# A change to a kernel

A Trainium2 kernel in Tile for eight cores. Each change is traced through the code before it is run; then its result is given, and at the end why.

## The reference

~~~python
import math
import jax, jax.numpy as jnp
from jax import lax
import numpy as np
D_MODEL = 1024
BATCH = 1
SEQ = 256
DEPTH = 2
MLA_HEADS = 8
MLA_NOPE = 64
MLA_ROPE = 32
MLA_QK = MLA_NOPE + MLA_ROPE
MLA_V = 64
Q_LORA = 384
KV_LORA = 256
ROPE_THETA = 10000.0
Q_BLOCK = 128
MLA_WIDTH = MLA_HEADS * MLA_V
HG_HEADS = 4
HG_DK = 128
HG_DV = 128
HG_CHUNK = 32
HG_KW = HG_HEADS * HG_DK
HG_WIDTH = HG_HEADS * HG_DV
D_FF = -(-8 * D_MODEL // (3 * 256)) * 256
NORM_EPS = 1e-6
IN_SPLITS = (Q_LORA, KV_LORA, MLA_ROPE, HG_KW, HG_KW, HG_WIDTH, HG_WIDTH, D_MODEL, D_MODEL)
D_IN = sum(IN_SPLITS)
kernel_name = "hybrid_mla_hgrn2_gated_merge"
def rms_norm(x, g):
    xf = x.astype(jnp.float32)
    y = xf * lax.rsqrt(jnp.mean(xf * xf, axis=-1, keepdims=True) + NORM_EPS)
    return (y * g.astype(jnp.float32)).astype(x.dtype)
def rope_tables(seq):
    pos = jnp.arange(seq, dtype=jnp.float32)
    inv_freq = 1.0 / (ROPE_THETA ** (jnp.arange(0, MLA_ROPE, 2, dtype=jnp.float32) / MLA_ROPE))
    ang = pos[:, None] * inv_freq[None, :]
    return jnp.cos(ang), jnp.sin(ang)
def apply_rope(x, cos, sin):
    half = x.shape[-1] // 2
    xf = x.astype(jnp.float32)
    x1, x2 = xf[..., :half], xf[..., half:]
    return jnp.concatenate([x1 * cos - x2 * sin, x1 * sin + x2 * cos], axis=-1).astype(x.dtype)
def mla_mixer(c_q, c_kv, k_pe, norm_cq, w_uq, norm_ckv, w_ukv, q_norm, k_norm, cos, sin):
    B, T, _ = c_q.shape
    q = (rms_norm(c_q, norm_cq) @ w_uq).reshape(B, T, MLA_HEADS, MLA_QK)
    kv = (rms_norm(c_kv, norm_ckv) @ w_ukv).reshape(B, T, MLA_HEADS, MLA_NOPE + MLA_V)
    k_nope, v = kv[..., :MLA_NOPE], kv[..., MLA_NOPE:]
    k = jnp.concatenate([k_nope, jnp.broadcast_to(k_pe[:, :, None, :], (B, T, MLA_HEADS, MLA_ROPE))], axis=-1)
    q = rms_norm(q, q_norm)
    k = rms_norm(k, k_norm)
    c, s = cos[:, None, :], sin[:, None, :]
    q = jnp.concatenate([q[..., :MLA_NOPE], apply_rope(q[..., MLA_NOPE:], c, s)], axis=-1)
    k = jnp.concatenate([k[..., :MLA_NOPE], apply_rope(k[..., MLA_NOPE:], c, s)], axis=-1)
    scale = MLA_QK ** -0.5
    outs = []
    for blk in range(T // Q_BLOCK):
        s0 = blk * Q_BLOCK
        s1 = s0 + Q_BLOCK
        qb, kb, vb = q[:, s0:s1], k[:, :s1], v[:, :s1]
        logits = jnp.einsum('bqhd,bkhd->bhqk', qb, kb).astype(jnp.float32) * scale
        mask = (s0 + jnp.arange(Q_BLOCK))[:, None] >= jnp.arange(s1)[None, :]
        logits = jnp.where(mask, logits, -jnp.inf)
        p = jax.nn.softmax(logits, axis=-1).astype(v.dtype)
        outs.append(jnp.einsum('bhqk,bkhd->bqhd', p, vb))
    return jnp.concatenate(outs, axis=1).reshape(B, T, MLA_WIDTH)
def hgrn2_mixer(q, f_logit, i, g, lb, out_norm):
    B, T, _ = q.shape
    N, C = T // HG_CHUNK, HG_CHUNK
    lbf = lb.astype(jnp.float32)
    log_f = jnp.logaddexp(jnp.log(lbf), jnp.log1p(-lbf) + jax.nn.log_sigmoid(f_logit.astype(jnp.float32)))
    k = -jnp.expm1(log_f)
    def to_chunks(a, d):
        return a.astype(jnp.float32).reshape(B, N, C, HG_HEADS, d).transpose(1, 0, 3, 2, 4)
    qc = to_chunks(q, HG_DK)
    kc = to_chunks(k, HG_DK)
    vc = to_chunks(i, HG_DV)
    bc = jnp.cumsum(to_chunks(log_f, HG_DK), axis=3)
    causal = jnp.arange(C)[:, None] >= jnp.arange(C)[None, :]
    def step(S, inp):
        qx, kx, vx, bx = inp
        b_last = bx[:, :, -1:, :]
        o_inter = jnp.einsum('bhck,bhkv->bhcv', qx * jnp.exp(bx), S)
        diff = bx[:, :, :, None, :] - bx[:, :, None, :, :]
        decay = jnp.exp(jnp.where(causal[:, :, None], diff, -jnp.inf))
        A = jnp.einsum('bhtk,bhsk,bhtsk->bhts', qx, kx, decay)
        o_intra = jnp.einsum('bhts,bhsv->bhtv', A, vx)
        S_new = jnp.exp(b_last[:, :, 0, :])[..., None] * S + jnp.einsum('bhsk,bhsv->bhkv', kx * jnp.exp(b_last - bx), vx)
        return S_new, o_inter + o_intra
    S0 = jnp.zeros((B, HG_HEADS, HG_DK, HG_DV), jnp.float32)
    _, o = lax.scan(step, S0, (qc, kc, vc, bc))
    o = o.transpose(1, 0, 3, 2, 4).reshape(B, T, HG_HEADS, HG_DV).astype(q.dtype)
    o = rms_norm(o, out_norm) * jax.nn.silu(g.reshape(B, T, HG_HEADS, HG_DV))
    return o.reshape(B, T, HG_WIDTH)
def setup_float32(seed: int = 0) -> dict:
    key = jax.random.key(0)
    ks = jax.random.split(key, 20)
    def w(k, shape, fan_in):
        return jax.random.normal(k, shape, jnp.float32) * fan_in ** -0.5
    def gain(k, shape):
        return 1.0 + 0.02 * jax.random.normal(k, shape, jnp.float32)
    L = DEPTH
    return {
        "x": jax.random.normal(ks[0], (BATCH, SEQ, D_MODEL), jnp.float32),
        "norm_mix": gain(ks[1], (L, D_MODEL)),
        "w_in": w(ks[2], (L, D_MODEL, D_IN), D_MODEL),
        "mla_norm_cq": gain(ks[3], (L, Q_LORA)),
        "mla_w_uq": w(ks[4], (L, Q_LORA, MLA_HEADS * MLA_QK), Q_LORA),
        "mla_norm_ckv": gain(ks[5], (L, KV_LORA)),
        "mla_w_ukv": w(ks[6], (L, KV_LORA, MLA_HEADS * (MLA_NOPE + MLA_V)), KV_LORA),
        "mla_q_norm": gain(ks[7], (L, MLA_QK)),
        "mla_k_norm": gain(ks[8], (L, MLA_QK)),
        "hg_lb_logits": 0.5 * jax.random.normal(ks[9], (L, HG_KW), jnp.float32),
        "hg_out_norm": gain(ks[10], (L, HG_DV)),
        "w_proj_a": w(ks[11], (L, MLA_WIDTH, D_MODEL), MLA_WIDTH),
        "w_proj_b": w(ks[12], (L, HG_WIDTH, D_MODEL), HG_WIDTH),
        "w_out": w(ks[13], (L, D_MODEL, D_MODEL), D_MODEL),
        "norm_ffn": gain(ks[14], (L, D_MODEL)),
        "w_gate": w(ks[15], (L, D_MODEL, D_FF), D_MODEL),
        "w_up": w(ks[16], (L, D_MODEL, D_FF), D_MODEL),
        "w_down": w(ks[17], (L, D_FF, D_MODEL), D_FF),
    }
def reference_float32(x, norm_mix, w_in, mla_norm_cq, mla_w_uq, mla_norm_ckv, mla_w_ukv, mla_q_norm, mla_k_norm,
              hg_lb_logits, hg_out_norm, w_proj_a, w_proj_b, w_out, norm_ffn, w_gate, w_up, w_down):
    T = x.shape[1]
    cos, sin = rope_tables(T)
    p = jax.nn.softmax(hg_lb_logits.astype(jnp.float32), axis=0)
    lower_bounds = jnp.maximum(jnp.cumsum(p, axis=0) - p[0:1], 0.0)
    offsets = [int(o) for o in np.cumsum(IN_SPLITS)[:-1]]
    for l in range(DEPTH):
        h = rms_norm(x, norm_mix[l])
        z = h @ w_in[l]
        c_q, c_kv, k_pe, hq, hf, hi, hg, g_a, g_b = jnp.split(z, offsets, axis=-1)
        y_a = mla_mixer(c_q, c_kv, k_pe, mla_norm_cq[l], mla_w_uq[l], mla_norm_ckv[l], mla_w_ukv[l],
                        mla_q_norm[l], mla_k_norm[l], cos, sin) @ w_proj_a[l]
        y_b = hgrn2_mixer(hq, hf, hi, hg, lower_bounds[l], hg_out_norm[l]) @ w_proj_b[l]
        y = jax.nn.sigmoid(g_a) * y_a + jax.nn.sigmoid(g_b) * y_b
        x = x + y @ w_out[l]
        h = rms_norm(x, norm_ffn[l])
        x = x + (jax.nn.silu(h @ w_gate[l]) * (h @ w_up[l])) @ w_down[l]
    return x
_drawn_inputs = setup_float32
def setup_float32(seed=0):
    import zlib
    import numpy as np
    out = dict(_drawn_inputs(seed))
    spreads = {}
    factors = {'mla_norm_cq': 8.0,
     'mla_norm_ckv': 8.0,
     'mla_q_norm': 8.0,
     'mla_k_norm': 8.0,
     'hg_out_norm': 5.457}
    for name, (base, spread) in spreads.items():
        noise = np.random.default_rng([zlib.crc32(name.encode()), seed]).standard_normal(out[name].shape)
        drawn = base * np.exp(spread * noise) if base else spread * noise
        out[name] = __import__('jax').numpy.asarray(drawn.astype(out[name].dtype))
    for name, factor in factors.items():
        out[name] = (out[name] * factor).astype(out[name].dtype)
    return out
def setup_inputs():
    return {k: jnp.asarray(v).astype(jnp.bfloat16) for k, v in setup_float32(0).items()}
def reference(**inputs):
    out = reference_float32(**{k: v.astype(jnp.float32) for k, v in inputs.items()})
    return jax.tree.map(lambda v: v.astype(jnp.bfloat16), out)
~~~

## The kernel

This version passes the check below. Parts that the changes do not touch are left out, as marked.

~~~python
import numpy as np
import ml_dtypes
import concourse.bass as bass
from concourse import mybir
FP32 = mybir.dt.float32
BF16 = mybir.dt.bfloat16
FP16 = mybir.dt.float16
AF = mybir.ActivationFunctionType
OP = mybir.AluOpType
AX = mybir.AxisListType
ALL8 = ("core_a", "core_b", "hbm")
GROUPS = [list(range(8))]
T = 256
EPS = 1e-6
O_CKV, O_KPE, O_HQ, O_HF, O_HI, O_HG, O_GA, O_GB = 384, 640, 672, 1184, 1696, 2208, 2720, 3744
FF_CHUNKS = [(0, 128), (128, 128), (256, 96)]
def input_shard_spec():
    return {
        "mla_w_uq": (None, None, ALL8),
        "mla_w_ukv": (None, None, ALL8),
        "mla_norm_cq": (None, ALL8),
        "mla_norm_ckv": (None, ALL8),
# ... lines 23 to 63 left out
def kernel(tc, ins, outs):
    nc = tc.nc
    from contextlib import ExitStack
    with ExitStack() as es:
        sb = es.enter_context(tc.sbuf_pool(name="sb", bufs=1))
        ps = es.enter_context(tc.psum_pool(name="ps", bufs=1))
        _Kernel(tc, nc, ins, outs[0], sb, ps).run()
class _Plan:
    LAT = {"PE": 200, "DVE": 130, "ACT": 145, "POOL": 120, "SEND": 400, "DMA": 340, "W": 900, "W2": 900, "SP": 600}
    def __init__(self):
        self.tasks = []
        self.war = []
        self.wr = {}
        self.rd = {}
    def add(self, eng, dur, fn, r=(), w=(), fill=None):
        i = len(self.tasks)
        deps = {}
        def dep(j, soft):
            deps[j] = deps.get(j, True) and soft
        for k in r:
            if k in self.wr:
                dep(self.wr[k], False)
        war = []
        for k in w:
            if k in self.wr:
                dep(self.wr[k], False)
                war.append(self.wr[k])
            for j in self.rd.get(k, ()):
                dep(j, False)
                war.append(j)
        self.war.append(war)
# ... lines 95 to 102 left out
    def run(self):
# ... lines 104 to 109 left out
        for i in range(n - 1, -1, -1):
            eng, dur = self.tasks[i][:2]
            lp[i] = dur + max([lp[j] + self.lat(i, j) for j in succ[i]], default=0)
        left = [len(t[3]) for t in self.tasks]
        ready = [0.0] * n
# ... lines 115 to 120 left out
        while any(queue.values()):
# ... lines 122 to 136 left out
            for j in succ[i]:
                ready[j] = max(ready[j], t0 + dur + self.lat(i, j))
                left[j] -= 1
                if not left[j]:
# ... lines 141 to 144 left out
        after = {}
# ... lines 146 to 151 left out
        for _, i in order:
            self.tasks[i][2]()
            for _ in range(after.get(i, 0)):
                self.filler()
    def lat(self, i, j):
        a, b = self.tasks[i][0], self.tasks[j][0]
        return 0 if a == b == "PE" else self.LAT.get(a, 0)
def _dv(n, k=1):
    return 69 + 1.04 * n + 57 * (k - 1)
def _av(n, sb=0):
    return 51 + 0.833 * n + 43 * sb
class _Kernel:
    def __init__(self, tc, nc, ins, out, sb, ps):
        self.tc, self.nc, self.ins, self.out, self.sb, self.psp = tc, nc, ins, out, sb, ps
        self.plan = _Plan()
        self.tiles = {}
        self.bank = [ps.tile([128, 512], FP32, name=f"bank{i}") for i in range(8)]
        self.W = [dict(), dict()]
        self.anchor = None
        self.anchors = {}
    def T(self, name, shape, dt=FP32):
        if name not in self.tiles:
            self.tiles[name] = self.sb.tile(shape, dt, name=name)
        return self.tiles[name]
    def pe(self, dur, fn, r, w, fill=None):
        return self.plan.add("PE", dur, fn, r, w, fill)
    def filler(self, n=128):
        self.nc.tensor.matmul(self.bank[4][:, 0:n], lhsT=self.ones16[:, 0:128], rhs=self.ones16[:, 0:n], start=True, stop=True)
    def dv(self, dur, fn, r, w):
        return self.plan.add("DVE", dur, fn, r, w)
    def ac(self, dur, fn, r, w):
        return self.plan.add("ACT", dur, fn, r, w)
    def po(self, dur, fn, r, w):
        return self.plan.add("POOL", dur, fn, r, w)
    def tt(self, out, a, b, op=OP.mult):
        return self.nc.vector.tensor_tensor(out=out, in0=a, in1=b, op=op)
    def ts(self, out, a, s1, op0=OP.mult, s2=None, op1=None):
        if s2 is None:
            return self.nc.vector.tensor_scalar(out=out, in0=a, scalar1=s1, scalar2=None, op0=op0)
        return self.nc.vector.tensor_scalar(out=out, in0=a, scalar1=s1, scalar2=s2, op0=op0, op1=op1)
    def stt(self, out, a, s, b, op0=OP.mult, op1=OP.mult):
        return self.nc.vector.scalar_tensor_tensor(out=out, in0=a, scalar=s, in1=b, op0=op0, op1=op1)
    def act(self, out, in_, func, **kw):
        return self.nc.scalar.activation(out, in_, func, **kw)
    def mm(self, out, lhsT, rhs, start=True, stop=True, **kw):
        return self.nc.tensor.matmul(out, lhsT=lhsT, rhs=rhs, start=start, stop=stop, **kw)
    def rsqrt(self, out, in_):
        shp = list(in_.shape)
        n = int(np.prod(shp[1:]))
        mh = self.mh[:, 0:n]
        if len(shp) == 3:
            mh = mh.rearrange("p (a b) -> p a b", b=shp[2])
        self.nc.gpsimd.tensor_tensor(out=out, in0=in_, in1=mh, op=OP.pow)
# ... lines 205 to 209 left out
            def send(slot=slot, dst=dst, src=src, pat=pat, kind=kind):
                cc = st["cc"]
                inc = cc.remote_dma_broadcast_einops(dst, src, remote_sem=cc.sems[slot], **{kind: pat})
                cc.wait_inc(cc.sems[slot], inc, acquire=[dst])
# ... lines 214 to 218 left out
    def open_block(self):
        st = self.block = {"outs": [], "sent": []}
        def open_():
            st["cm"] = self.tc.collective(replica_groups=GROUPS, shared_outs=st["outs"], sems=len(st["outs"]))
            st["cc"] = st["cm"].__enter__()
        self.plan.add("POOL", 120, open_, [], ["cc"])
    def close_block(self):
        st = self.block
        self.plan.add("CLOSE", 0, lambda: st["cm"].__exit__(None, None, None), st["sent"], ["cc"])
    def wdma(self, ns, out, in_, key, eng=None):
        anchor = self.anchor
        def go():
            i = (eng or self.nc.sync).dma_start(out=out, in_=in_)
            if anchor is not None:
                self.tc.add_manual_dep(i.ins, self.anchors[anchor].ins.name,
                                       mybir.DependencyInfo(mybir.DependencyClass.Sync, mybir.DependencyReason.DATA),
                                       reason="weights after")
        if anchor is not None and ("sp:" + anchor) not in self.plan.wr:
            self.plan.add("SP", 0, lambda: None, ["an:" + anchor], ["sp:" + anchor])
        self.plan.add("W" if eng is None else "W2", max(ns, 420) if eng is None else 800, go, ["sp:" + anchor] if anchor is not None else [], [key])
    def mark(self, name, task_fn):
        def go():
            self.anchors[name] = task_fn()
        return go
    def wz(self, l, name, cols, n):
        t = self.T(f"wz_{name}{l}", [128, 8, n], BF16)
        for i, (dst, c, w) in enumerate(cols):
            self.wdma(8 * max(w, 31) * 1.425, t[:, :, dst:dst + w],
                      self.ins["w_in"][l, :, bass.ds(c, w)].rearrange("(k p) n -> p k n", p=128), f"w:{name}{l}.{i}")
        self.W[l][name] = (t, [f"w:{name}{l}.{i}" for i in range(len(cols))])
    def lat_weights(self, l):
        nc, ins = self.nc, self.ins
        self.wz(l, "lat", [(0, self.c48, 48), (48, self.c32 + O_CKV, 32), (80, self.c4 + O_KPE, 4)], 84)
        gb, gr = self.T(f"grb{l}", [84, 1], BF16), self.T(f"gr{l}", [84, 1])
        if l:
            nc.gpsimd.memset(gb[:], 1.0)
            self.wdma(20, gb[0:48, :], ins["mla_norm_cq"][l].unsqueeze(1), f"w:grb{l}.0")
            self.wdma(14, gb[48:80, :], ins["mla_norm_ckv"][l].unsqueeze(1), f"w:grb{l}.1")
        self.dv(69, lambda: nc.vector.tensor_copy(gr[:], gb[:]), [f"w:grb{l}.0", f"w:grb{l}.1"] + ([] if l else ["nmf"]), [f"gr{l}"])
    def q_weights(self, l):
        self.wz(l, "hf", [(0, self.h128 + O_HF, 128)], 128)
        self.wz(l, "hq", [(0, self.h128 + O_HQ, 128)], 128)
    def v_weights(self, l):
        self.wz(l, "hi", [(0, self.oth + O_HI, 64), (64, self.c64 + O_HI, 64)], 128)
        self.wz(l, "hg", [(0, self.c64 + O_HG, 64)], 64)
    def gate_weights(self, l):
        self.wz(l, "ga", [(0, self.c128 + O_GA, 128)], 128)
        self.wz(l, "gb", [(0, self.c128 + O_GB, 128)], 128)
# ... lines 267 to 281 left out
    def up_prep(self, l, after):
        nc = self.nc
        V, qn = nc.vector, self.T(f"qn{l}", [128, 2, 96], BF16)
        qf, gk, gkr = self.T(f"qf{l}", [128, 2, 96]), self.T(f"gk{l}", [96, 1]), self.T(f"gkr{l}", [1, 64])
        self.W[l]["gk"] = gk
        nc.gpsimd.memset(gk[:], 1.0)
        gt = self.T(f"gt{l}", [128, 2, 2, 2, 32])
        rt = self.rope
        self.dv(169, lambda: V.tensor_copy(qf[:], qn[:]), [f"w:qn{l}.0", f"w:qn{l}.1", after], [f"qf{l}"])
        gp = self.bank[7][0:64, 500:501]
        self.dv(70, lambda: self.tt(gkr[:], qf[0:1, 0, 0:64], qf[0:1, 1, 0:64]), [f"qf{l}"], [f"gkr{l}"])
        self.pe(40, lambda: self.mm(gp, gkr[:], self.onesf[0:1, :]), [f"gkr{l}"], ["b7"])
        self.dv(70, lambda: V.tensor_copy(gk[0:64, :], gp), ["b7"], [f"gk{l}"])
        for a in range(2):
            def gains(a=a):
                g = qf[:, a, 64:96].unsqueeze(1).unsqueeze(1).to_broadcast([128, 2, 2, 32])
                self.tt(gt[:, :, :, a, :], rt.rearrange("p j (s c) -> p j s c", s=2), g)
            self.dv(202, gains, [f"qf{l}", "w:ch"], [f"gcs{l}.{a}"])
# ... lines 300 to 325 left out
            def bounds():
                self.ts(hi[:], th[:], 0.25, OP.mult, 0.75, OP.add)
                self.ts(lo[:], th[:], -0.25, OP.mult, 0.25, OP.add)
            self.dv(140, bounds, ["lbth"], ["lb"])
    def proj_weights(self, l):
        ins = self.ins
        t = self.T(f"wab{l}", [128, 8, 128], BF16)
        self.wdma(728, t[64:128], ins["w_proj_b"][l].rearrange("(r p) n -> p r n", p=64), f"w:b{l}")
        self.wdma(728, t[0:64], ins["w_proj_a"][l].rearrange("(r p) n -> p r n", p=64), f"w:a{l}")
        self.W[l]["ab"] = t
        t = self.T(f"wo{l}", [128, 8, 128], BF16)
        self.wdma(1456, t[:], ins["w_out"][l].rearrange("(k p) n -> p k n", p=128), f"w:o{l}")
        self.W[l]["o"] = t
    def ffn_weights(self, l):
        ins = self.ins
        for nm, key in (("g", "w_gate"), ("up", "w_up")):
            t = self.T(f"w{nm}{l}", [128, 8, 352], BF16)
            self.wdma(2170, t[:], ins[key][l].rearrange("(k p) n -> p k n", p=128), f"w:{nm}{l}")
            self.W[l][nm] = t
        t = self.T(f"wd{l}", [128, 3, 1024], BF16)
        self.wdma(1590, t[:, 0:2, :], ins["w_down"][l, 0:256].rearrange("(k p) n -> p k n", p=128), f"w:d{l}.0")
        self.wdma(596, t[0:96, 2, :], ins["w_down"][l, 256:352], f"w:d{l}.1")
        self.W[l]["d"] = t
    def load(self):
        nc, ins = self.nc, self.ins
        ident, blob, kpe = _tables()
        x = ins["x"]
        act_q = nc.scalar
        self.xt = self.T("xt", [128, 2, 1024], BF16)
        nm8 = self.T("nm8", [8, 128], BF16)
        self.wdma(20, nm8[:], ins["norm_mix"][0].rearrange("(k p) -> k p", p=128), "w:nm8", act_q)
        gb = self.T("grb0", [84, 1], BF16)
        nc.gpsimd.memset(gb[:], 1.0)
        self.wdma(20, gb[0:48, :], ins["mla_norm_cq"][0].unsqueeze(1), "w:grb0.0", act_q)
        self.wdma(14, gb[48:80, :], ins["mla_norm_ckv"][0].unsqueeze(1), "w:grb0.1", act_q)
        qn = self.T("qn0", [128, 2, 96], BF16)
        self.wdma(137, qn[:, 0, :], ins["mla_q_norm"][0:1, :].to_broadcast([128, 96]), "w:qn0.0", act_q)
        self.wdma(137, qn[:, 1, :], ins["mla_k_norm"][0:1, :].to_broadcast([128, 96]), "w:qn0.1", act_q)
        self.cb = self.T("cb", [128, 128], BF16)
        self.wdma(100, self.cb[:], nc.inline_tensor(ident, name="tident")[:, :], "w:cb")
        for j in range(2):
            self.wdma(800, self.xt[:, j, :], x[0, j * 128:(j + 1) * 128, :], f"w:x{j}")
        pn = self.bank[7][:].bitcast(BF16)[:, 0:8]
        self.nmf = self.T("nmf", [128, 8])
        self.identb = self.cb[:, 0:128]
        self.pe(100, lambda: nc.tensor.transpose(pn, nm8[:], self.cb[0:8, 0:8]), ["w:nm8", "w:cb"], ["b7"], self.bank[7][:, 256:512])
        self.dv(73, lambda: nc.vector.tensor_copy(self.nmf[:], pn), ["b7"], ["nmf"])
        pid = nc.sync.partition_id()
        self.c48, self.c32, self.c4 = pid * 48, pid * 32, pid * 4
        self.c64, self.c128 = pid * 64, pid * 128
        self.h128 = (pid // 2) * 128
        self.oth = self.h128 + self.h128 + 64 - self.c64
        self.lat_weights(0)
        self.q_weights(0)
        bt = self.T("blob", [128, 609])
        self.wdma(820, bt[:], nc.inline_tensor(blob, name="tblob")[:, :], "w:ch")
        self.rope = bt[:, 0:128].rearrange("p (j c) -> p j c", j=2)
        self.idf = bt[:, 128:256]
        self.ident16 = bt[:].bitcast(FP16)[:, 512:640]
        self.hgm = bt[:].bitcast(FP16)[:, 640:1088].rearrange("p (l c) -> p l c", l=7)
        self.cneg = bt[:].bitcast(BF16)[:, 1088:1216]
        self.sel = bt[:].bitcast(BF16)[:, 1216:1218]
        self.kpe_t = nc.inline_tensor(kpe, name="tkpe")
    def load_after_lat(self, l):
        ins = self.ins
        self.anchor = f"lst{l}"
        if l == 0:
            self.v_weights(0)
            self.xown = self.T("xown", [128, 2, 128], BF16)
            self.wdma(364, self.xown[:], ins["x"][0, :, bass.ds(self.c128, 128)].rearrange("(j p) d -> p j d", p=128), "w:xown")
        self.gate_weights(l)
        self.small(l)
        self.proj_weights(l)
        self.ffn_weights(l)
        if l == 0:
            self.lat_weights(1)
    def load_in_ffn(self):
        self.anchor = "ffn0"
        self.q_weights(1)
        self.v_weights(1)
        self.up_weights(1)
    def consts(self):
        nc = self.nc
        nc.scalar.preload_act_table_set("exp_and_others")
        g = nc.gpsimd
        self.onesf = self.T("onesf", [8, 1])
        g.memset(self.onesf[:], 1.0)
        self.ones16 = self.T("ones16", [128, 256], FP16)
        g.memset(self.ones16[:], 1.0)
        self.onesb = self.T("onesb", [128, 1], BF16)
        g.memset(self.onesb[:], 1.0)
        self.mh = self.T("mh", [128, 8])
        g.memset(self.mh[:], -0.5)
        self.cmean = self.T("cmean", [128, 2])
        g.memset(self.cmean[:, 0:1], 1.0 / 384)
        g.memset(self.cmean[:, 1:2], 1.0 / 256)
        self.g8 = self.T("g8", [128, 2, 2, 4])
        g.memset(self.g8[:], 96 * EPS)
    def norm_cols(self, src, rk, nm, bsrc=None):
        T_ = self.T
        m, rc, em = self.T("m" + nm, [128, 2]), self.T("rc" + nm, [128, 2]), self.T("em" + nm, [128, 2])
        if bsrc is not None:
            self.dv(86, lambda: self.nc.vector.tensor_reduce(out=m[:], in_=bsrc[:].rearrange("p r c -> p c r"), op=OP.add, axis=AX.X),
                    rk, ["m" + nm])
        else:
            self.dv(70, lambda: self.ts(m[:], src, 1.0 / 1024, OP.mult, EPS, OP.add), rk, ["m" + nm])
        r16 = self.T("r16", [128, 2], FP16)
        self.po(664, lambda: self.rsqrt(r16[:], m[:]), ["m" + nm], ["r16"])
        self.po(664, lambda: self.rsqrt(rc[:], m[:]), ["m" + nm, "LST"], ["rc" + nm])
        self.dv(70, lambda: self.ts(em[:], m[:], EPS), ["m" + nm], ["em" + nm])
        return rc, m, em
    def norm_rows(self, rc, nm):
        r, r16 = self.T("r" + nm, [128, 256]), self.T("r16", [128, 2], FP16)
        pr = self.bank[7][:, 0:256]
        def bc():
            for j in range(2):
                self.mm(pr[:, j * 128:(j + 1) * 128], r16[:, j:j + 1].to_broadcast([128, 128]), self.ident16)
        self.pe(130, bc, ["r16", "w:ch"], ["b7"])
        self.ac(264, lambda: self.act(r[:], pr, AF.Copy), ["b7"], ["r" + nm])
        return r, pr
    def start(self):
        nc = self.nc
        ssq, junk = self.T("ssq0", [128, 2]), self.T("junk", [128, 1024], BF16)
        for _ in range(8):
            self.filler(256)
        xg, xlo = self.T("xg0", [128, 8, 256], FP16), self.T("xlo", [128, 8, 256], FP16)
        self.xlo = xlo
        slots = [(1, 0), (2, 0), (3, 0), (5, 0), (6, 0)]
        for k in range(8):
            b, c = slots[k % 5]
            pt = self.bank[b][:].bitcast(BF16)[:, 2 * c:2 * c + 256]
            key = f"b{b}"
            for j in range(2):
                self.pe(70, lambda k=k, j=j, pt=pt: nc.tensor.transpose(
                    pt[:, j * 128:(j + 1) * 128], self.xt[:, j, k * 128:(k + 1) * 128], self.identb),
                    [f"w:x{j}", "w:cb"], [key])
            self.ac(358, lambda k=k, pt=pt: self.act(xg[:, k, :], pt, AF.Copy, scale=self.nmf[:, k:k + 1]),
                    [key, "nmf"], [f"xg0.{k}"])
            self.dv(396, lambda k=k, pt=pt: self.stt(xlo[:, k, :], pt, self.nmf[:, k:k + 1], xg[:, k, :], OP.mult, OP.subtract),
                    [key, f"xg0.{k}"], [f"xlo.{k}"])
        for j in range(2):
            self.ac(1040, lambda j=j: self.act(junk[:], self.xt[:, j, :], AF.Square, accum_out=ssq[:, j:j + 1]),
                    [f"w:x{j}"] + (["xg0.7"] if j else []), [f"ssq0.{j}"])
        return xg
    def mixer(self, l, xg, nm):
        nc, W = self.nc, self.W[l]
        V, g = nc.vector, nc.gpsimd
        T, tt, ts, stt, act, mm = self.T, self.tt, self.ts, self.stt, self.act, self.mm
        pe, dv, ac, po_ = self.pe, self.dv, self.ac, self.po
        B = self.bank
        hi = slice(64, 128)
        H = [slice(0, 128), slice(128, 256)]
        hp = l == 0
        nl = 2 if hp else 1
        X0 = [f"xg0.{k}" for k in range(8)] if hp else ["XG" + nm + ".0"]
        X1 = [] if hp else ["XG" + nm + ".1"]
        XA = X0 + X1
        def wk(n):
            return W[n][1]
        def zmm(out, w, src, c=slice(0, 256)):
            for k in range(8):
                i = mm(out, w[:, k, :], src[:, k, c], k == 0, k == 7)
            return i
        zz = [B[0][0:84, 0:128], B[0 if hp else 1][0:84, 128:256]]
        z0 = B[0][0:84, 0:256]
        zk = ["b0", "b0" if hp else "b1"]
        wl = W["lat"][0]
        if hp:
            for k in range(8):
                pe(120, lambda k=k: mm(z0, wl[:, k, :], xg[:, k, :], k == 0, False), [f"xg0.{k}"] + wk("lat"), ["b0"])
            for k in range(8):
                pe(120, lambda k=k: mm(z0, wl[:, k, :], self.xlo[:, k, :], False, k == 7), [f"xlo.{k}"], ["b0"])
        else:
            for h in range(2):
                pe(530, lambda h=h: zmm(zz[h], wl, xg, H[h]), wk("lat") + (X0, X1)[h], [zk[h]], zz[h])
        lat = T(f"lat{l}", [84, nl, 256], FP16)
        lsq = T("lsq", [84, 256], BF16)
        lst = T(f"lst{l}", [128, 2, 2])
        gl = T(f"gr{l}", [84, 1])
        sm = B[7][:, 496:512]
        for h in range(2):
            if hp:
                ac(250, lambda h=h: act(lat[:, 0, H[h]], zz[h], AF.Copy, scale=gl[:]), [zk[h], f"gr{l}"], [f"lat.{h}"])
            else:
                dv(_dv(128, 2), lambda h=h: ts(lat[:, 0, H[h]], zz[h], gl[:]), [zk[h], f"gr{l}"], [f"lat.{h}"])
            if hp:
                dv(_dv(128, 2), lambda h=h: stt(lat[:, 1, H[h]], zz[h], gl[:], lat[:, 0, H[h]], OP.mult, OP.subtract),
                   [zk[h], f"lat.{h}"], [f"lat.{h}"])
            ac(_av(128), lambda h=h: act(lsq[:, H[h]], zz[h], AF.Square), [zk[h]], [f"lsq.{h}"])
            pe(30, lambda h=h: mm(sm[:, 2 * h:2 * h + 2], lsq[:, H[h]], self.sel[0:84, :]), [f"lsq.{h}", "w:ch"], ["b7"])
            go = lambda h=h: tt(lst[:, h], sm[:, 2 * h:2 * h + 2], self.cmean[:])
            dv(73, self.mark(f"lst{l}", go) if h else go, ["b7"], [f"lst.{h}"] + ([f"an:lst{l}"] if h else []))
        LAT = T(f"LAT{l}", [84, 8, nl, 256], FP16)
        LST = T(f"LST{l}", [128, 8, 4])
        ns = 956 if hp else 478
        self.exchange(f"L{l}", [
            ("LAT.0", LAT[:, :, :, H[0]], lat[:, :, H[0]], "R p a f -> S p R a f", "repeat", ["lat.0"], ns),
            ("LAT.1", LAT[:, :, :, H[1]], lat[:, :, H[1]], "R p a f -> S p R a f", "repeat", ["lat.1"], ns),
            ("LST", LST[:], lst[:].rearrange("p j c -> p (j c)"), "R p f -> S p R f", "repeat", ["lst.0", "lst.1"], 46)])
        self.load_after_lat(l)
        if l:
            self.up_prep(1, "lst.1")
        if hp:
            rcol, mcol, emcol = self.norm_cols(T("ssq0", [128, 2])[:], ["ssq0.0", "ssq0.1"], nm)
        else:
            rcol, mcol, emcol = self.norm_cols(None, ["ST" + nm], nm, T("ST" + nm, [128, 8, 2]))
        r, rp = self.norm_rows(rcol, nm)
        rk = "r" + nm
        z1, z2, z3, zi = B[2][:, 0:256], B[3][:, 0:256], B[5][:, 0:256], B[5][:, 256:512]
        pe(1050, lambda: zmm(z1, W["hf"][0], xg), XA + wk("hf"), ["b2"], z1)
        hfr, th = T("hfr", [128, 256]), T("thf", [128, 256])
        dv(335, lambda: tt(hfr[:], z1, r[:]), ["b2", rk], ["hfr"])
        ac(307, lambda: act(th[:], hfr[:], AF.Tanh, scale=0.5), ["hfr"], ["thf"])
        F = [T(f"F_{i}", [128, 256 >> i]) for i in range(8)]
        if l == 0:
            ac(264, lambda: act(F[0][:], th[:], AF.Copy, scale=0.5, bias=0.5), ["thf"], ["F0"])
        else:
            ac(307, lambda: act(F[0][:], th[:], AF.Identity, scale=self.lblo[:], bias=self.lbhi[:]), ["thf", "lb"], ["F0"])
        K0, KS = T("K0", [128, 256], FP16), T("KS", [128, 256], FP16)
        dv(335, lambda: stt(K0[:], F[0][:], 1.0, r[:], OP.subtract, OP.mult), ["F0", rk], ["K0"])
        pe(1050, lambda: zmm(z2, W["hq"][0], xg), XA + wk("hq"), ["b3"], z2)
        Q0, QP = T("Q0", [128, 256], FP16), T("QP", [128, 256], FP16)
        ac(264, lambda: act(Q0[:], z2, AF.Copy), ["b3"], ["Q0"])
        dv(335, lambda: tt(QP[:], z2, F[0][:]), ["b3", "F0"], ["QP"])
        VI = T("VI", [128, 2, 128], FP16)
        for j in range(2):
            def vmm(j=j):
                for k in range(8):
                    mm(zi[:, H[j]], xg[:, k, H[j]], W["hi"][0][:, k, :], k == 0, k == 7)
            pe(530, vmm, (X0, X1)[j] + X0[:1] + wk("hi") if not hp else XA + wk("hi"), ["b5"])
        ac(264, lambda: act(VI[:].rearrange("p j v -> p (j v)"), zi, AF.Copy), ["b5"], ["VI"])
        for i in range(7):
            def chain(i=i):
                fv = F[i][:].rearrange("p (b two) -> p b two", two=2)
                tt(F[i + 1][:], fv[:, :, 0], fv[:, :, 1])
            dv(_dv(128 >> i), chain, [f"F{i}"], [f"F{i + 1}"])
        po = B[3][:, 0:256]
        pd = B[1][:, 0:256].rearrange("p (d two c) -> p d two c", d=2, two=2)
        q0 = Q0[:].rearrange("p (d c two) -> p d two c", d=2, two=2)
        def diag():
            for par, Kp in ((0, K0), (1, KS)):
                for d in range(2):
                    mm(pd[:, d, par, :], Kp[:, H[d]], q0[:, d, par, :])
        Ad = T("Ad", [128, 2, 128], FP16)
        adv = Ad[:].rearrange("p d (c two) -> p d two c", two=2)
        f0 = F[0][:].rearrange("p (b two) -> p b two", two=2)
        kv0, ks0 = [t[:].rearrange("p (b two) -> p b two", two=2) for t in (K0, KS)]
        ac(200, lambda: act(ks0[:, :, 1], kv0[:, :, 1], AF.Copy), ["K0"], ["KS"])
        po_(411, lambda: g.tensor_tensor(out=ks0[:, :, 0], in0=kv0[:, :, 0], in1=f0[:, :, 1], op=OP.mult), ["K0", "F0"], ["KS"])
        pe(130, diag, ["K0", "KS", "Q0"], ["b1"])
        for d in range(2):
            dv(202, lambda d=d: tt(adv[:, d], pd[:, d], self.hgm[:, 0:2, :]), ["b1", "w:ch"], [f"Ad.{d}"])
        def odiag():
            for d in range(2):
                mm(po[:, H[d]], VI[:, d, :], Ad[:, d, :], d == 0, False, skip_group_check=True)
        pe(130, odiag, ["Ad.0", "Ad.1", "VI"], ["b3"])
        for lv in range(8):
            hs = 1 << lv
            qv = QP[:].rearrange("p (b two h) -> p b two h", two=2, h=hs)
            ov = po.rearrange("p (b two h) -> p b two h", two=2, h=hs)
            nb = 128 // (2 * hs) if lv < 7 else 1
            ak = f"b{2 - lv % 2}"
            A = B[2 - lv % 2][:, 0:128].rearrange("p (d c) -> p d c", d=2)
            Am = T(f"Am{lv % 4}", [128, 2, 64], FP16)
            amk = f"Am{lv % 4}"
            Kc, kk = KS, "KS"
            if lv == 0:
                pass
            elif lv < 6:
                def ma(A=A, Kc=Kc, qv=qv, nb=nb, hs=hs):
                    for d in range(2):
                        mm(A[:, d, :].rearrange("p (b h) -> p b h", h=hs), Kc[:, H[d]], qv[:, d * nb:(d + 1) * nb, 1, :])
                def mo(Am=Am, ov=ov, nb=nb, hs=hs):
                    for d in range(2):
                        mm(ov[:, d * nb:(d + 1) * nb, 1, :], VI[:, d, :], Am[:, d, :].rearrange("p (b h) -> p b h", h=hs),
                           False, False, skip_group_check=True)
                pe(70, ma, [kk, "QP"], [ak])
                dv(202, lambda A=A, Am=Am, lv=lv: tt(Am[:], A, self.hgm[:, lv + 1, :].unsqueeze(1).to_broadcast([128, 2, 64])),
                   [ak, "w:ch"], [amk])
                pe(70, mo, [amk, "VI"], ["b3"])
            elif lv == 6:
                def ma(A=A):
                    for d in range(2):
                        mm(A[0:64, d, :], KS[:, d * 128:d * 128 + 64], QP[:, d * 128 + 64:(d + 1) * 128])
                def mo(Am=Am):
                    for d in range(2):
                        mm(po[:, d * 128 + 64:(d + 1) * 128], VI[0:64, d, :], Am[0:64, d, :], False, False, skip_group_check=True)
                pe(70, ma, ["KS", "QP"], [ak])
                ac(158, lambda A=A, Am=Am: act(Am[0:64], A[0:64], AF.Copy), [ak], [amk])
                pe(70, mo, [amk, "VI"], ["b3"])
            else:
                Af, Amf = A.rearrange("p a b -> p (a b)"), Am[:].rearrange("p a b -> p (a b)")
                pe(60, lambda Af=Af: mm(Af, KS[:, 0:128], QP[:, 128:256]), ["KS", "QP"], [ak])
                ac(158, lambda Af=Af, Amf=Amf: act(Amf, Af, AF.Copy), [ak], [amk])
                pe(60, lambda Amf=Amf: mm(po[:, 128:256], VI[:, 0, :], Amf, False, True, skip_group_check=True), [amk, "VI"], ["b3"])
            if lv < 7:
                n2 = 256 // (2 * hs)
                fv = F[lv][:].rearrange("p (b two) -> p b two", two=2)
                dv(202, lambda qv=qv, fv=fv, n2=n2, hs=hs: tt(qv[:, :, 1, :], qv[:, :, 1, :], fv[:, :, 0:1].to_broadcast([128, n2, hs])),
                   [f"F{lv}"], ["QP"])
                if lv:
                    kv = KS[:].rearrange("p (b two h) -> p b two h", two=2, h=hs)
                    po_(355, lambda kv=kv, fv=fv, n2=n2, hs=hs: g.tensor_tensor(
                        out=kv[:, :, 0, :], in0=kv[:, :, 0, :], in1=fv[:, :, 1:2].to_broadcast([128, n2, hs]), op=OP.mult),
                        [f"F{lv}"], ["KS"])
        hgr, thg, G = T("hgr", [128, 256]), T("thg", [128, 256]), T("G", [128, 256])
        pe(800, lambda: zmm(z3[hi, :], W["hg"][0], xg), XA + wk("hg"), ["b5"], z3)
        dv(335, lambda: tt(hgr[hi], z3[hi, :], r[hi]), ["b5", rk], ["hgr"])
        ac(307, lambda: act(thg[hi], hgr[hi], AF.Tanh, scale=0.5), ["hgr"], ["thg"])
        dv(335, lambda: stt(G[hi], thg[hi], 1.0, hgr[hi], OP.add, OP.mult), ["thg", "hgr"], ["G"])
        osq, mo_, ro = T("osq", [128, 256], BF16), T("mo", [128, 2]), T("ro", [128, 2], FP16)
        pso = B[2][:, 0:2]
        ac(264, lambda: act(osq[:], po, AF.Square), ["b3"], ["osq"])
        def colsum():
            for j in range(2):
                mm(pso[:, j:j + 1], osq[:, H[j]], self.onesb[:])
        pe(30, colsum, ["osq"], ["b2"])
        dv(71, lambda: stt(mo_[:], pso, 1.0 / 128, emcol[:], OP.mult, OP.add), ["b2", "em" + nm], ["mo"])
        po_(664, lambda: self.rsqrt(ro[:], mo_[:]), ["mo"], ["ro"])
        dv(396, lambda: stt(G[hi], po[hi, :], W["on"][hi], G[hi]), ["b3", f"onf{l}", "G"], ["G"])
        pro = B[1][hi, 0:256]
        def bro():
            for j in range(2):
                mm(pro[:, H[j]], ro[:, j:j + 1].to_broadcast([128, 64]), self.ident16)
        pe(130, bro, ["ro"], ["b1"])
        yb = T(f"yb{l}", [128, 256], FP16)
        dv(335, lambda: tt(yb[hi], G[hi], pro), ["G", "b1"], ["yb"])
        if hp:
            self.own_x()
        UJ = [B[6][:, 0:256], B[0][:, 0:256]]
        ub = ["b6", "b0"]
        wu = W["u"][0]
        for j in range(2):
            def up(j=j):
                for a in range(nl):
                    for R in range(8):
                        n = 256 if a == 0 else 192
                        mm(UJ[j][:, 0:n], LAT[:, R, a, H[j]], wu[:, R, 0:n], a == 0 and R == 0, a == nl - 1 and R == 7)
            pe(900 * nl, up, [f"LAT.{j}"] + wk("u"), [ub[j]], UJ[j] if j == 0 else None)
        m6, w6, rc = T("m6", [128, 2, 6]), T("w6", [128, 2, 6]), T("rc", [128, 2, 2])
        m3 = T("m3", [128, 2, 2])
        def red():
            V.tensor_reduce(out=m3[:].rearrange("p j c -> p (j c)"), in_=LST[:].rearrange("p r c -> p c r"), op=OP.add, axis=AX.X)
            tt(m6[:, :, 0:3], m3[:, :, 0:1].to_broadcast([128, 2, 3]), emcol[:].unsqueeze(2).to_broadcast([128, 2, 3]), OP.add)
            tt(m6[:, :, 3:5], m3[:, :, 1:2].to_broadcast([128, 2, 2]), emcol[:].unsqueeze(2).to_broadcast([128, 2, 2]), OP.add)
        dv(500, red, ["LST", "em" + nm], ["m6"])
        dv(71, lambda: V.tensor_copy(m6[:, :, 5], mcol[:]), ["m" + nm], ["m6b"])
        po_(983, lambda: self.rsqrt(rc[:], m6[:, :, 0:4:3]), ["m6"], ["rc"])
        dv(110, lambda: V.reciprocal(w6[:], m6[:]), ["m6", "m6b"], ["w6"])
        SQ, g6 = T("SQ", [128, 2, 192]), T("g6", [128, 2, 2, 3])
        for j in range(2):
            ac(_av(192), lambda j=j: act(SQ[:, j], UJ[j][:, 0:192], AF.Square), [ub[j]], [f"SQ.{j}"])
            dv(269, lambda j=j: V.tensor_reduce(out=g6[:, j].rearrange("p a b -> p (a b)"),
                                                in_=SQ[:, j].rearrange("p (g e) -> p g e", e=32), op=OP.add, axis=AX.X),
               [f"SQ.{j}"], [f"g6.{j}"])
        g8, ms = self.g8, T("ms", [128, 2, 2])
        dv(82, lambda: tt(g8[:, :, :, 0:3], g6[:], w6[:].rearrange("p j (a b) -> p j a b", b=3)), ["g6.0", "g6.1", "w6"], ["g8"])
        dv(86, lambda: V.tensor_reduce(out=ms[:], in_=g8[:], op=OP.add, axis=AX.X), ["g8"], ["ms"])
        rq, rkk, qs, ks = T("rq", [128, 2]), T("rk", [128, 2]), T("qs", [128, 2]), T("ks", [128, 2, 2])
        po_(664, lambda: self.rsqrt(rkk[:], ms[:, :, 1]), ["ms"], ["rk"])
        po_(664, lambda: self.rsqrt(rq[:], ms[:, :, 0]), ["ms"], ["rq"])
        dv(71, lambda: stt(qs[:], rq[:], SQ96, rc[:, :, 0]), ["rq", "rc"], ["qs"])
        def kscale():
            tt(ks[:, :, 0], rkk[:], rc[:, :, 1])
            tt(ks[:, :, 1], rkk[:], rcol[:])
        dv(142, kscale, ["rk", "rc", "rc" + nm], ["ks"])
        qdt = FP32 if hp else FP16
        qid = self.idf if hp else self.ident16
        idk = "w:ch"
        QK = T(f"QK{l}", [128, 2, 2, 96], qdt)
        RT = T("RT", [128, 2, 2, 2, 32])
        gt = T(f"gt{l}", [128, 2, 2, 2, 32])
        for j in range(2):
            ac(_av(64), lambda j=j: act(QK[:, 0, j, 0:64], UJ[j][:, 0:64], AF.Copy), [ub[j]], [f"Qn.{j}"])
        for j in range(2):
            X = UJ[j][:, 0:192].rearrange("p (a c) -> p a c", a=2)[:, :, 64:96]
            dv(202, lambda j=j, X=X: tt(RT[:, j], X.unsqueeze(1).to_broadcast([128, 2, 2, 32]), gt[:, j]),
               [ub[j], f"gcs{l}.0", f"gcs{l}.1"], [f"RT.{j}"])
        for o in range(2):
            dv(135, lambda o=o: tt(QK[:, :, :, 64 + o * 16:80 + o * 16],
                                   RT[:, :, 0, :, o * 16:o * 16 + 16].rearrange("p j a c -> p a j c"),
                                   RT[:, :, 1, :, 16 - o * 16:32 - o * 16].rearrange("p j a c -> p a j c"), OP.add),
               ["RT.0", "RT.1"], [f"Qp.{o}"])
        for j in range(2):
            ac(_av(64, 1), lambda j=j: act(QK[:, 1, j, 0:64], UJ[j][:, 96:160], AF.Copy, scale=ks[:, j, 0:1]), [ub[j], "ks"], [f"Kn.{j}"])
        dv(135, lambda: tt(QK[:, 1, :, 64:96], QK[:, 1, :, 64:96], ks[:, :, 1:2].to_broadcast([128, 2, 32])), ["Qp.0", "Qp.1", "ks"], ["Kp"])
        sg = {}
        for n, b in (("ga", 7), ("gb", 7)):
            z = B[b][:, 0:256]
            for q in range(2):
                def zq(n=n, z=z, q=q):
                    for k in range(4 * q, 4 * q + 4):
                        mm(z, W[n][0][:, k, :], xg[:, k, :], k == 0, k == 7)
                pe(525, zq, XA + wk(n), [f"b{b}"])
            s = T("s" + n, [128, 256])
            ac(264, lambda s=s, z=z: act(s[:], z, AF.Copy), [f"b{b}"], ["s" + n])
            po_(650, lambda s=s: g.tensor_tensor(out=s[:], in0=s[:], in1=r[:], op=OP.mult), [rk], ["s" + n])
            ac(307, lambda s=s: act(s[:], s[:], AF.Tanh, scale=0.5), [], ["s" + n])
            sg[n] = s
        pt = [(B[5] if hp else B[5][:].bitcast(FP16))[0:96, a * 256:(a + 1) * 256].rearrange("p (j t) -> p j t", j=2) for a in range(2)]
        QKT = T(f"QKT{l}", [96, 2, 256], qdt)
        def trans(a):
            for j in range(2):
                nc.tensor.transpose(pt[a][:, j, :], QK[:, a, j, :], qid)
        pe(270, lambda: trans(0), ["Qn.0", "Qn.1", "Qp.0", "Qp.1", idk], ["b5"])
        ac(264, lambda: act(QKT[:, 0, :], pt[0].rearrange("p j t -> p (j t)"), AF.Copy), ["b5"], ["QT"])
        VA = T("VA", [128, 2, 64], FP16)
        for j in range(2):
            ac(200, lambda j=j: act(VA[:, j], UJ[j][:, 192:256], AF.Copy, scale=rc[:, j, 1:2]), [ub[j], "rc"], [f"VA.{j}"])
        pe(270, lambda: trans(1), ["Kn.0", "Kn.1", "Kp", idk], ["b5"])
        ac(357, lambda: act(QKT[:, 1, :], pt[1].rearrange("p j t -> p (j t)"), AF.Copy, scale=W["gk"][:]), ["b5", f"gk{l}"], ["KT"])
        L = B[7][:, 0:384]
        def logits(j):
            if j == 0:
                mm(L[:, 0:128], QKT[:, 0, 0:128], QKT[:, 1, 0:128], True, False)
                mm(L[:, 0:128], self.identb, self.cneg, False, True)
            else:
                mm(L[:, 128:384], QKT[:, 0, 128:256], QKT[:, 1, :], True, False)
                mm(L[:, 256:384], self.identb, self.cneg, False, True)
        mx, nb_, sm_, rs = T("mx", [128, 2]), T("nb", [128, 2]), T("sm", [128, 2]), T("rs", [128, 2], FP16)
        P, PT, rsb = T("P", [128, 384], FP16), T("PT", [128, 384], FP16), T("rsb", [64, 256])
        pp = [B[5][:, 0:128], B[6][:, 0:256]]
        tb = ["b5", "b6"]
        pya = [B[5][0:64, 128:256], B[6][0:64, 256:384]]
        ya = T(f"ya{l}", [64, 256], FP16)
        for j in range(2):
            pe((290 if hp else 120) + 200 * j * hp + 53 * j, lambda j=j: logits(j), ["QT", "KT"], ["b7"])
        for j, cs in ((0, slice(0, 128)), (1, slice(128, 384))):
            n = 128 * (j + 1)
            dv(_dv(n), lambda j=j, cs=cs: V.reduce_max(mx[:, j:j + 1], L[:, cs], axis=AX.X), ["b7"], [f"mx.{j}"])
            dv(70, lambda j=j: stt(nb_[:, j:j + 1], mx[:, j:j + 1], -1.0, qs[:, j:j + 1]), [f"mx.{j}", "qs"], [f"nb.{j}"])
            ac(_av(n) + 280, lambda j=j, cs=cs: act(P[:, cs], L[:, cs], AF.Exp, scale=qs[:, j:j + 1], bias=nb_[:, j:j + 1],
                                                    accum_out=sm_[:, j:j + 1]), ["b7", f"nb.{j}", "qs"], [f"P.{j}"])
            def recip(j=j):
                with nc.allow_low_precision(reason="one value rounded for a product with fp16 operands"):
                    V.reciprocal(rs[:, j:j + 1], sm_[:, j:j + 1])
            dv(75, recip, [f"P.{j}"], [f"rs.{j}"])
            prs = B[0][0:64, H[j]]
            pe(66, lambda j=j, prs=prs: mm(prs, rs[:, j:j + 1].to_broadcast([128, 64]), self.ident16), [f"rs.{j}", "w:ch"], ["b0"])
            ac(158, lambda j=j, prs=prs: act(rsb[:, H[j]], prs, AF.Copy), ["b0"], [f"rsb.{j}"])
            def pT(j=j, cs=cs):
                for i in range(j + 1):
                    c = cs.start + i * 128
                    mm(pp[j][:, i * 128:(i + 1) * 128], P[:, c:c + 128], self.ident16)
            pe(60 * (j + 1), pT, [f"P.{j}", "w:ch"], [tb[j]])
            if j == 0:
                ac(158, lambda cs=cs: act(PT[:, cs], pp[0], AF.Copy), ["b5"], ["PT.0"])
            else:
                ac(264, lambda cs=cs: act(PT[:, cs], pp[1], AF.Copy), ["b6"], ["PT.1"])
            def pv(j=j):
                if j == 0:
                    mm(pya[0], VA[:, 0, :], PT[:, 0:128])
                else:
                    mm(pya[1], VA[:, 0, :], PT[:, 128:256], True, False)
                    mm(pya[1], VA[:, 1, :], PT[:, 256:384], False, True)
            pe(60 * (j + 1), pv, [f"PT.{j}", "VA.0"] + ["VA.1"] * j, [tb[j]])
            dv(202, lambda j=j: tt(ya[:, H[j]], pya[j], rsb[:, H[j]]), [tb[j], f"rsb.{j}"], [f"ya.{j}"])
        YA, YB = T(f"YA{l}", [64, 8, 256], FP16), T(f"YB{l}", [128, 8, 256], FP16)
        self.exchange(f"Y{l}", [
            ("YB", YB[hi], yb[hi], "R p f -> S p R f", "repeat", ["yb"], 728),
            ("YA.0", YA[:, :, H[0]], ya[:, H[0]], "R p f -> S p R f", "repeat", ["ya.0"], 364),
            ("YA.1", YA[:, :, H[1]], ya[:, H[1]], "R p f -> S p R f", "repeat", ["ya.1"], 364)])
        self.small_prep(l, "ya.1")
        pb, pa = B[3][:, 0:256], [B[1][:, 0:128], B[2][:, 0:128]]
        wab = W["ab"]
        def projb():
            for R in range(8):
                mm(pb, wab[hi, R, :], YB[hi, R, :], R == 0, R == 7)
# ... lines 794 to 798 left out
            def proja(h=h):
                for R in range(8):
                    mm(pa[h], wab[0:64, R, :], YA[:, R, H[h]], R == 0, R == 7)
# ... lines 802 to 807 left out
        for h in range(2):
            pe(530, lambda h=h: zmm(xo[h], W["o"], Y2, H[h]), [f"Y2.{h}", f"w:o{l}"], [f"b{5 - 5 * h}"], xo[h])
        return self.resid(xo, ["b5", "b0"], W["nf"], f"nff{l}", f"a{l}", 0.5)
    def resid(self, delta, dk, gain, gk, nm, scale):
        T = self.T
        H = [slice(0, 128), slice(128, 256)]
# ... lines 814 to 832 left out
        XG, ST = T("XG" + nm, [128, 8, 256], FP16), T("ST" + nm, [128, 8, 2])
        self.exchange("X" + nm, [
            (f"XG{nm}.{h}", XG[:, :, H[h]], xo[:, H[h]], "R p f -> S p R f", "repeat", [f"xgo.{h}"], 728) for h in range(2)] + [
            ("ST" + nm, ST[:], st[:], "R p f -> S p R f", "repeat", ["st"], 23)])
        return XG
    def ffn(self, l, xg, nm):
        nc, W, T, mm = self.nc, self.W[l], self.T, self.mm
        V, B = nc.vector, self.bank
        H = [slice(0, 128), slice(128, 256)]
        ST = T("ST" + nm, [128, 8, 2])
# ... lines 843 to 846 left out
        self.dv(80, lambda: V.reciprocal(r2[:], m4[:]), ["fm4"], ["fr2"])
        gb, ub, tb = ["b0", "b1"], ["b6", "b2"], ["b5", "b3"]
        p7 = B[7][:].bitcast(FP16)[0:96, 0:128]
        bank = {f"b{i}": B[i] for i in range(8)}
        hdt = T("hdT", [128, 3, 256], FP16)
        for h in range(2):
# ... lines 853 to 855 left out
            def proj(p, w, q, h=h):
                for k in range(4 * q, 4 * q + 4):
                    i = mm(p, xg[:, k, H[h]], w[:, k, :], k == 0, k == 7)
                return i
            for q in range(2):
                fn = lambda pg=pg, proj=proj, q=q: proj(pg, W["g"], q)
                first = (l, h, q) == (0, 0, 0)
                self.pe(725, self.mark("ffn0", fn) if first else fn, [f"XG{nm}.{h}", f"w:g{l}"] + ["b6"] * h,
                        [gb[h]] + (["an:ffn0"] if first else []))
            for q in range(2):
                self.pe(725, lambda pu=pu, proj=proj, q=q: proj(pu, W["up"], q), [f"XG{nm}.{h}", f"w:up{l}", gb[h]], [ub[h]])
            self.ac(_av(352) + 93, lambda h=h, pg=pg, th=th: self.act(th[:], pg, AF.Tanh, scale=rh[:, h:h + 1]), [gb[h], "frh"], [f"fth.{h}"])
            self.dv(_dv(352), lambda pg=pg, th=th: self.stt(th[:], th[:], 1.0, pg, OP.add, OP.mult), [gb[h]], [f"fth.{h}"])
            self.dv(_dv(352, 2), lambda h=h, pu=pu, th=th, hd=hd: self.stt(hd[:], th[:], r2[:, h:h + 1], pu), [ub[h], f"fth.{h}", "fr2"], [f"fhd.{h}"])
            def tr(hd=hd, pt=pt):
                for m_, (c0, n) in enumerate(FF_CHUNKS):
                    nc.tensor.transpose(pt[:, m_, :] if m_ < 2 else p7, hd[:, c0:c0 + n], self.ident16)
# ... lines 873 to 877 left out
        PF, RV = T("PF", [128, 2, 8, 128], FP16), T(f"RV{l}", [128, 2, 8, 128], FP16)
        banks = {(0, 0): 0, (0, 1): 6, (1, 0): 1, (1, 1): 2}
        for h in range(2):
            for q in range(2):
                b = banks[h, q]
                pf = B[b][:].rearrange("p (s t) -> p s t", s=4)
                def down(h=h, q=q, pf=pf):
                    for s in range(4):
                        S = q * 4 + s
                        for m_, (c0, n) in enumerate(FF_CHUNKS):
                            mm(pf[:, s, :], W["d"][0:n, m_, S * 128:(S + 1) * 128], hdt[0:n, m_, H[h]], m_ == 0, m_ == 2)
# ... lines 889 to 897 left out
            def total(h=h):
                for R in range(8):
                    mm(pr[h], self.ident16, RV[:, h, R, :], R == 0, R == 7)
# ... lines 901 to 915 left out
    def own_x(self):
        px = self.bank[5][:].bitcast(BF16)[:, 0:256]
        xres = self.T("xres0", [128, 256])
        def tr():
            for j in range(2):
                self.nc.tensor.transpose(px[:, j * 128:(j + 1) * 128], self.xown[:, j, :], self.identb)
        self.pe(140, tr, ["w:xown", "w:cb"], ["b5"])
        self.ac(264, lambda: self.act(xres[:], px, AF.Copy), ["b5"], ["xres0"])
        self.xres, self.xk = xres, "xres0"
    def run(self):
        self.open_block()
        self.consts()
        self.load()
        xg, nm = self.start(), "x0"
        self.up_weights(0)
        self.up_prep(0, "xlo.7")
        for l in range(2):
            xg = self.mixer(l, xg, nm)
            xg = self.ffn(l, xg, f"a{l}")
            nm = f"f{l}"
        self.finish(xg)
        self.close_block()
        self.plan.filler = self.filler
# ... lines 939 to 942 left out
~~~

## The check

Each version is built for the chip and then run in the instruction-level simulator with its race detector on. The run must end, and the outputs must be finite and agree with the reference within bounds. A version can fail by a data race, a semaphore race, a deadlock, NaN or inf, wrong values, a read of memory that it has not written, or a refusal by the build. The simulator fills memory that was never written with NaN and refuses most reads of bytes that still belong to an earlier tile. Tile gives a tile its slot at its first write; tiles of one tag take their slots in the order in which the code first writes them, while other ready work may be reordered; a deadlock over slots is found when the kernel is built.

## Change 1, to the kernel above

~~~diff
--- before.py
+++ after.py
@@ -475,10 +475,10 @@
         B = self.bank
         hi = slice(64, 128)
         H = [slice(0, 128), slice(128, 256)]
-        hp = l == 0
+        hp = False
         nl = 2 if hp else 1
-        X0 = [f"xg0.{k}" for k in range(8)] if hp else ["XG" + nm + ".0"]
-        X1 = [] if hp else ["XG" + nm + ".1"]
+        X0 = [f"xg0.{k}" for k in range(8)] if l == 0 else ["XG" + nm + ".0"]
+        X1 = [] if l == 0 else ["XG" + nm + ".1"]
         XA = X0 + X1
         def wk(n):
             return W[n][1]
@@ -525,7 +525,7 @@
         self.load_after_lat(l)
         if l:
             self.up_prep(1, "lst.1")
-        if hp:
+        if l == 0:
             rcol, mcol, emcol = self.norm_cols(T("ssq0", [128, 2])[:], ["ssq0.0", "ssq0.1"], nm)
         else:
             rcol, mcol, emcol = self.norm_cols(None, ["ST" + nm], nm, T("ST" + nm, [128, 8, 2]))
@@ -650,7 +650,7 @@
         pe(130, bro, ["ro"], ["b1"])
         yb = T(f"yb{l}", [128, 256], FP16)
         dv(335, lambda: tt(yb[hi], G[hi], pro), ["G", "b1"], ["yb"])
-        if hp:
+        if l == 0:
             self.own_x()
         UJ = [B[6][:, 0:256], B[0][:, 0:256]]
         ub = ["b6", "b0"]
~~~

### Trace

1. The diff, in order.
   - `hp = False` in both layers. In layer 0 this sets `nl` to 1, drops the `xlo` matmuls and the low half of `lat`, moves the second latent half to bank 1, and makes `QK0`/`QKT0` FP16 with `ident16`.
   - `X0`, `X1` keep their layer-0 lists through `l == 0`.
   - `norm_cols` keeps its `ssq0` source in layer 0.
   - `own_x()` is still called in layer 0.

2. Shapes. `lat0` is [84,1,256] FP16 and `LAT0` is [84,8,1,256]. The exchange pattern "R p a f -> S p R a f" has a=1, on both sides. In `up`, `a` runs only over 0, so n=256; R=0 starts and R=7 stops with `a == nl - 1`. Each `UJ[j]` receives one complete group of eight matmuls, and columns 192:256 are still written. These close.

3. Latent banks. `zz[0]` is bank 0 columns 0:128 and `zz[1]` is bank 1 columns 128:256, with keys b0 and b1. Each half runs its own start at k=0 and stop at k=7, so no start clears another open group. The later `diag` write of bank 1 carries key b1, after the readers `lat.1` and `lsq.1`.

4. Does the second half wait for `xg0`? Its reads are `wk("lat") + (X0, X1)[h]`; with h=1 and X1 empty, only the weight keys remain. The b1 key supplies only the readers of bank 1: bank 1 holds k=0 and k=5 in `slots`, so the task follows `xg0.5` and `xlo.5`. Nothing printed names `xg0.1` to `xg0.4`, `xg0.6` or `xg0.7`, of which `xg0.6` and `xg0.7` are the last two. If emitted ahead of those writes, the matmul would read unwritten bytes.

5. Plan times for that gap. With ACT running the copies back to back and `xg0.0` ending at E, `xg0.7` starts near E+6·358=2148. DVE starts `xlo.0` near E+145 and finishes `xlo.5` near E+145+6·396=2521; with 130 latency the second half is ready near 2651, after `xg0.7` has begun. The k=7 transpose waits on bank 3, last read by `xlo.2` near E+1333, early enough. A `Square` of 1040 between `xg0.5` and `xg0.7` would reverse the order, but the j=0 Square needs only `w:x0`, available before the first copy, which needs both x halves; j=1 waits on `xg0.7`. The selection lines of `run` are left out. The order is probable rather than enforced by keys; once emitted after the writes, Tile adds the true dependency.

6. Same question for VI: j=1 lists `X0[:1]` plus the `hi` weights. Those weights are anchored on `lst0`, downstream of both latent halves, and the `w:hi` latency puts it well past `xg0.7`.

7. Operand legality. `pt` becomes `B[5]` bitcast to FP16, 96 partitions, two 256-column areas, with FP16 input and identity. `QK0`, `QKT0`, `LAT0` have layer-specific names, so no dtype clashes with layer 1. The mask matmul is a separate bf16 instruction into the fp32 group. `xlo` is still written though unread, and `xlo.7` still exists for `up_prep`.

8. What does layer 0 lose in value? Before, `xg + xlo` and the two-part `lat` carried both residuals of FP16 rounding, and QK was fp32. Now `xg`, `lat` and `QK` are each rounded to FP16, about 2e-4 rms each, so q and k carry about 4e-4.

9. How much does attention amplify it? `mla_q_norm` and `mla_k_norm` are multiplied by 8. Unit-rms q and k of 96 elements, scaled by 96^-0.5, give logits of spread about 64. An error of 4e-4 on each side moves a logit by roughly 0.03 to 0.04. Rows with two near-equal top keys change their probabilities by up to about one per cent, and `mla_norm_ckv` times 8 makes V about 8 in size, so `ya` moves by around 0.1 in such a head.

10. Layer 1 already runs this way, but its error goes nearly straight to the output. Layer 0's error enters x, against a row a few units large, perhaps a few tenths of a per cent. Layer 1 multiplies that by its own spread of 64, giving logit shifts of several tenths and probability shifts of ten per cent on close rows. The final error grows several times over the earlier version. The check's bound is not printed, so this is likely rather than certain.

11. Weighing: shapes, banks and dtypes close; the missing `xg0.6`/`xg0.7` key is a smaller risk that plan times cover. The leading risk is precision: finite outputs outside the bound because both layers' sharp softmaxes compound. The forecast is wrong values, with a pass quite possible.

Verdict before the run: it gives wrong values (chance of passing: 39 in 100).

### Result

The version gave wrong values.

~~~text
AssertionError: relative error 2.427186e-02 > 2e-2
assert 0.024271864955576324 < 0.02
~~~

## Why change 1 failed

Another version passed the same check. Against the failing version:

~~~diff
--- before.py
+++ after.py
@@ -475,10 +475,10 @@
         B = self.bank
         hi = slice(64, 128)
         H = [slice(0, 128), slice(128, 256)]
-        hp = False
+        hp = l == 0
         nl = 2 if hp else 1
-        X0 = [f"xg0.{k}" for k in range(8)] if l == 0 else ["XG" + nm + ".0"]
-        X1 = [] if l == 0 else ["XG" + nm + ".1"]
+        X0 = [f"xg0.{k}" for k in range(8)] if hp else ["XG" + nm + ".0"]
+        X1 = [] if hp else ["XG" + nm + ".1"]
         XA = X0 + X1
         def wk(n):
             return W[n][1]
@@ -492,9 +492,7 @@
         wl = W["lat"][0]
         if hp:
             for k in range(8):
-                pe(120, lambda k=k: mm(z0, wl[:, k, :], xg[:, k, :], k == 0, False), [f"xg0.{k}"] + wk("lat"), ["b0"])
-            for k in range(8):
-                pe(120, lambda k=k: mm(z0, wl[:, k, :], self.xlo[:, k, :], False, k == 7), [f"xlo.{k}"], ["b0"])
+                pe(120, lambda k=k: mm(z0, wl[:, k, :], xg[:, k, :], k == 0, k == 7), [f"xg0.{k}"] + wk("lat"), ["b0"])
         else:
             for h in range(2):
                 pe(530, lambda h=h: zmm(zz[h], wl, xg, H[h]), wk("lat") + (X0, X1)[h], [zk[h]], zz[h])
@@ -525,7 +523,7 @@
         self.load_after_lat(l)
         if l:
             self.up_prep(1, "lst.1")
-        if l == 0:
+        if hp:
             rcol, mcol, emcol = self.norm_cols(T("ssq0", [128, 2])[:], ["ssq0.0", "ssq0.1"], nm)
         else:
             rcol, mcol, emcol = self.norm_cols(None, ["ST" + nm], nm, T("ST" + nm, [128, 8, 2]))
@@ -650,7 +648,7 @@
         pe(130, bro, ["ro"], ["b1"])
         yb = T(f"yb{l}", [128, 256], FP16)
         dv(335, lambda: tt(yb[hi], G[hi], pro), ["G", "b1"], ["yb"])
-        if l == 0:
+        if hp:
             self.own_x()
         UJ = [B[6][:, 0:256], B[0][:, 0:256]]
         ub = ["b6", "b0"]
~~~

The message reports a relative error of 2.427186e-02 against a bound of 2e-2, so the outputs were finite but too imprecise. `hp = False` makes layer 0 store `lat` as one FP16 copy (`nl` = 1), so LAT0 carries no `stt(lat[:, 1, H[h]], ...)` residual; it makes `qdt` FP16, so `QK0` and `QKT0` are rounded too; and it skips the `self.xlo` matmuls. The gains `mla_q_norm` and `mla_k_norm` are scaled by 8 each, so logits spread over tens and a rounding of a few 1e-4 in q or k shifts them by hundredths. That layer's error then enters the input of layer 1, whose softmax is equally sharp.

The repair restores `hp = l == 0`, and with it the latent residual and the FP32 q/k, while still leaving out the `xlo` matmuls. So the pieces that matter lie among the residual of `lat` and the FP32 `QK`; which of the two weighs more is not run. The cure is real: it brings the error within the bound, though the passing version's own error is not printed. A chip would likely miss the bound too, since the rounding is in the kernel's own dtypes; not run. The rule, the bound, comes from the message; the dtypes come from the code.

The trace in hindsight. Steps 8 to 10 decided it: lost residuals, logit spread near 64, compounding over two layers. The size guesses there were estimates; the bound was unprinted, as step 10 said. Step 10's growth of several times over the earlier version is not shown by the run, since no passing version's error is printed. Step 8 lists the rounding of `xg` among the losses; the passing version drops the `xlo` matmuls as well, so that part alone does not break the bound. The missing `xg0.6` and `xg0.7` keys of steps 4 and 5 did not surface: the run reached the value comparison. The passing version lacks that gap, since its layer-0 loop names `xg0.{k}` for each k. Step 5 rested on left-out lines of `run`.

To carry over. When a change drops a low-order residual or narrows an operand that feeds a softmax with large gains, estimate the logit shift in absolute terms and follow it through the later layers before trusting the lower precision.
